# A change to a kernel

A Trainium2 kernel in raw Bass. Each change is traced through the code before it is run; then its result is given, and at the end why.

## The inputs

From the reference program:

~~~python
D_MODEL = 1024
BATCH = 1
SEQ = 512
DEPTH = 2
MEM_LEN = 256
D_FF = 2816
FFN_RES = 0.5
EPS = 1e-6
MIX_W = D_MODEL
CONV_W = D_MODEL // 4
CONV_LEN = 3
HG_HEAD_DIM = 64
HG_W = 3 * D_MODEL // 8
HG_HEADS = HG_W // HG_HEAD_DIM
HG_EXP_CLIP = 80.0
RW_HEAD_DIM = 64
RW_W = MIX_W - CONV_W - HG_W
RW_HEADS = RW_W // RW_HEAD_DIM
RW_DECAY_RANK = 64
RW_A_RANK = 64
RW_G_RANK = 128
RW_PROJ = 3 * RW_W + RW_DECAY_RANK + RW_A_RANK + RW_G_RANK
RW_SPLITS = (RW_W, 2 * RW_W, 3 * RW_W, 3 * RW_W + RW_DECAY_RANK, 3 * RW_W + RW_DECAY_RANK + RW_A_RANK)
RW_DECAY_SCALE = 0.606531
RW_GN_EPS = 64e-5
CONV_PROJ = 3 * CONV_W
HG_PROJ = 4 * HG_W
IN_W = CONV_PROJ + HG_PROJ + RW_PROJ
CHUNK = 64
XA_HEADS = 4
XA_HEAD_DIM = D_MODEL // XA_HEADS
DEPTH_2 = 1
A_HEADS = 4
A_QK_DIM = 64
A_V_DIM = 2 * A_QK_DIM
B_HEADS = 4
B_HEAD_DIM = 64
DILATED_PATTERNS = ((128, 1), (512, 4), (2048, 16))
DILATED_BLK = 128
C_HEADS = 4
C_HEAD_DIM = 64
IDX_HEADS = 8
IDX_DIM = 64
TOPK_MAX = 256
def setup_inputs(seed=0):
    out = dict(first_inputs(seed))
    for name, value in second_inputs(seed + 1).items():
        if name != "x":
            out[name + "_2"] = value
    return out
def setup_inputs(seed=0):
    import zlib
    import numpy as np
    out = dict(_drawn_inputs(seed))
    spreads = {}
    factors = {'conv_b': 3.071,
     'hgrn_lb_logits': 6.726,
     'hgrn_norm': 4.168,
     'rwkv_k_k': 6.96,
     'rwkv_ln_w': 4.694,
     'xattn_norm': 8.0,
     'mem_norm': 7.561,
     'ffn2_norm': 3.686,
     'lam_q1_2': 5.905,
     'lam_k1_2': 5.002,
     'norm_mem_2': 5.256,
     'norm_memkv_2': 3.691,
     'conv_b_2': 11.724,
     'lam_q2_2': 3.824,
     'lam_k2_2': 3.001}
    for name, (base, spread) in spreads.items():
        noise = np.random.default_rng([zlib.crc32(name.encode()), seed]).standard_normal(out[name].shape)
        drawn = base * np.exp(spread * noise) if base else spread * noise
        out[name] = jnp.asarray(drawn.astype(out[name].dtype))
    for name, factor in factors.items():
        out[name] = (out[name] * factor).astype(out[name].dtype)
    return out
~~~

## The kernel

This version passes the check below. Parts that the changes do not touch are left out, as marked.

~~~python
from contextlib import ExitStack, contextmanager
import math
import numpy as np
import concourse.bass as bass
from concourse import mybir
F32 = mybir.dt.float32
F32R = mybir.dt.float32r
I32 = mybir.dt.int32
ALU = mybir.AluOpType
ACT = mybir.ActivationFunctionType
AX = mybir.AxisListType
P = 128
D = 1024
S = 512
# ... lines 15 to 19 left out
C = 64
# ... lines 21 to 33 left out
LEVELS = (1, 2, 4, 8, 16, 32)
# ... lines 35 to 64 left out
    two = lambda m: np.concatenate([m, m], 0).astype(np.float32)
# ... lines 66 to 95 left out
        first, last = min(s.num for s in sems), max(s.num for s in sems)
# ... lines 97 to 106 left out
class Core:
    def __init__(self, nc, held):
        self.nc = nc
        at = (nc.sbuf_base + 31) // 32 * 32
# ... lines 111 to 157 left out
        self.ps = held.enter_context(nc.psum_tensor("ps", [P, 8, 512], F32))
        self.loaded = [held.enter_context(nc.semaphore(f"loaded{j}")) for j in range(RING)]
        self.n_loaded = [0] * RING
        self.rows = nc.dram_tensor("bias_rows", (HEADS, REACH), F32, kind="Internal").ap()
# ... lines 162 to 164 left out
    def c(self, name):
        return self.const[:, CONST[name][0]:CONST[name][0] + CONST[name][1]]
    def v1(self, name, k):
        at = self.layer * NV1 + VEC1[name][0] + k
# ... lines 169 to 173 left out
    def load_block(self, sp, j, block):
        rows, row, width = block
# ... lines 176 to 180 left out
def rms_norm(core, src, gain, n_tok=S, dst=None, parts=None):
# ... lines 182 to 185 left out
    with stage(nc, "squared", "summed", "rooted", "inverted", "scaled", "upper", "lower") as (
# ... lines 187 to 205 left out
        def _(dve):
# ... lines 207 to 209 left out
            for k in range(KD):
                to = whole[:, k, :] if parts else dst(k)
# ... lines 212 to 217 left out
class Stream:
    def __init__(self, core, halved, parted, used):
        self.core, self.halved, self.parted, self.used = core, halved, parted, used
        self.plan, self.values = [], []
        self.slot, self.before = [], []
    def add(self, part):
# ... lines 224 to 232 left out
        core, total = self.core, len(self.plan)
# ... lines 234 to 240 left out
        core.ahead = []
# ... lines 242 to 247 left out
        core, j, width = self.core, self.slot[n], self.plan[n][2]
# ... lines 249 to 253 left out
        core, j, width = self.core, self.slot[n], self.plan[n][2]
# ... lines 255 to 259 left out
    def some(self, pe, n, tiles, x, out, ready=None, aside=None, opens=True, closes=True):
        core, j = self.core, self.slot[n]
        pe.wait_ge(self.parted, n + 1)
        for k in tiles:
# ... lines 264 to 268 left out
            hi, lo = core.w_hi[j][:, k * P:(k + 1) * P], core.w_lo[j][:, k * P:(k + 1) * P]
# ... lines 270 to 294 left out
        self.core, self.sems = core, dict(zip(names, sems))
# ... lines 296 to 300 left out
        base = self.given[name]
# ... lines 302 to 306 left out
        self.base, self.no = phase.take("squared", KD), phase.take("summed", 1)
# ... lines 308 to 311 left out
        ph, core = self.phase, self.phase.core
# ... lines 313 to 317 left out
        ph, core = self.phase, self.phase.core
# ... lines 319 to 328 left out
        ph, core = self.phase, self.phase.core
# ... lines 330 to 332 left out
        ph, core = self.phase, self.phase.core
# ... lines 334 to 336 left out
        ph, core = self.phase, self.phase.core
# ... lines 338 to 347 left out
        self.columns = phase.core.small[:, 104:108]
    def scalar(self, act, k):
        super().scalar(act, k)
        ph, core = self.phase, self.phase.core
# ... lines 352 to 355 left out
        ph, core = self.phase, self.phase.core
# ... lines 357 to 365 left out
        ph, core = self.phase, self.phase.core
# ... lines 367 to 369 left out
        ph, core = self.phase, self.phase.core
# ... lines 371 to 376 left out
        ph, core = self.phase, self.phase.core
# ... lines 378 to 380 left out
        ph, core = self.phase, self.phase.core
        act.wait_ge(ph["step"], 2)
        act.activation(core.total2, core.total2, ACT.Sqrt, bias=core.eps(),
                       scale=1.0 / D).then_inc(ph["rooted2"], 1)
# ... lines 385 to 389 left out
        ph, core = self.phase, self.phase.core
# ... lines 391 to 398 left out
        ph, core = self.phase, self.phase.core
# ... lines 400 to 405 left out
        core = self.phase.core
# ... lines 407 to 424 left out
        self.phase, self.core, self.blocks, self.banks, self.norm = phase, phase.core, its_blocks, banks, norm
# ... lines 426 to 454 left out
        self.base = phase.take("mixed", self.pairs)
# ... lines 456 to 481 left out
        ph, core, p = self.phase, self.core, self.base + i // 2
        self.done(dve, i)
        ps = core.ps[:, self.bank(i), :]
# ... lines 485 to 496 left out
class ConvGated(Part):
# ... lines 498 to 500 left out
        self.base = phase.take("raw_in", self.n)
# ... lines 502 to 541 left out
    def taps(self, dve, i):
        ph, n = self.phase, self.base + i
        raw, to = self.raw[:, n % 4, :], self.conv[:, n % 4, :]
# ... lines 545 to 554 left out
        ph, core, k = self.phase, self.core, p - self.base // 2
# ... lines 556 to 559 left out
        ph, core, n = self.phase, self.core, self.base + i
# ... lines 561 to 580 left out
        self.base, self.first_banks = phase.take("added", KD), first_banks
# ... lines 582 to 598 left out
        ph, core = self.phase, self.core
# ... lines 600 to 612 left out
        self.base = phase.take(self.told, self.n)
# ... lines 614 to 631 left out
class Values(Part):
    def __init__(self, phase, its_blocks, x, tok_tiles, dst, bank_of, columns, columned, first_banks=None):
        super().__init__(phase, its_blocks, ())
        self.columns, self.columned = columns, columned
        self.x, self.tok_tiles, self.dst, self.bank_of, self.first_banks = x, tok_tiles, dst, bank_of, first_banks
        self.base = phase.take("copied", 2 * tok_tiles)
    def tensor_all(self, pe):
        ph, core = self.phase, self.core
        for n in range(self.n):
# ... lines 641 to 645 left out
            for t in range(self.tok_tiles):
                out = core.ps[:, self.bank_of(g, t), :]
                for k in range(2):
                    x_hi, x_lo = [x[:, 2 * b + k, t * P:(t + 1) * P] for x in self.x]
                    hi, lo = (a[slot][:, k * 512:(k + 1) * 512] for a in (core.w_hi, core.w_lo))
# ... lines 651 to 654 left out
    def vector_all(self, dve, beside=None):
# ... lines 656 to 667 left out
class MixIn(Project):
    slots, AHEAD, LORA = 3, 2, 3
    def __init__(self, phase, io, layer, norm, first_banks):
        core = phase.core
# ... lines 672 to 693 left out
        ph, core = self.phase, self.core
# ... lines 695 to 729 left out
        ph, core = self.phase, self.core
# ... lines 731 to 791 left out
    def vector_aside(self, dve, i, link):
        ph, core, p = self.phase, self.core, self.core.big
# ... lines 794 to 821 left out
                dve.tensor_tensor_scan(three(self.b)[:, m], core.c("runs"), three(self.t2)[:, m], 0.0, ALU.mult,
                                       ALU.add).then_inc(ph["cum"], 1)
# ... lines 824 to 846 left out
        if i in (18, 20):
# ... lines 848 to 850 left out
            for back in (1, 2):
                to = acc[:, n, back:S]
# ... lines 853 to 860 left out
class Recurrence:
    TURN_V, TURN_K, SCORES, UPDATES, INSIDE, ACROSS = 9, 10, 11, 12, 24, 25
    def __init__(self, phase, mix):
        core = phase.core
        self.phase, self.core, self.mix = phase, core, mix
# ... lines 866 to 878 left out
        at = (4 * m + c // 2) % 8 * C
        return self.core.ps[half(h), 4 + c % 2 + m // 2 * 2, at:at + C]
    def tensor(self, pe, i):
        ph, ps = self.phase, self.core.ps
# ... lines 883 to 896 left out
        if n is not None and not late:
# ... lines 898 to 905 left out
            for m, h, c in SYSTEMS:
                cols = slice(c * C, (c + 1) * C)
# ... lines 908 to 935 left out
        ph, ps = self.phase, self.core.ps
# ... lines 937 to 956 left out
    def differences(self, dve, n):
        ph, size = self.phase, LEVELS[n]
        cut = lambda a: a.rearrange("p (n s t) -> p n s t", s=2, t=size)
# ... lines 960 to 965 left out
    def form(self, dve, n):
        ph = self.phase
        cut = lambda a: a.rearrange("p (n s t) -> p n s t", s=2, t=LEVELS[n])
# ... lines 969 to 972 left out
    def pick(self, dve, n):
        ph, ps = self.phase, self.core.ps
# ... lines 975 to 980 left out
        size = LEVELS[n - 1] if n else C
# ... lines 982 to 984 left out
        for bank in range(4):
            to = later(self.att[:, bank * 384:(bank + 1) * 384])
# ... lines 987 to 989 left out
    def vector(self, dve, i, link):
# ... lines 991 to 998 left out
        row = lambda a, m: a[:, m * S:(m + 1) * S]
# ... lines 1000 to 1006 left out
        if 22 <= i < 25:
            m = i - 22
            dve.tensor_tensor_scan(row(self.state, m), row(self.falls, m), row(self.core.scr[:, 3, :], m), 0.0, ALU.mult,
                                   ALU.add).then_inc(ph["h_carried"], 1)
# ... lines 1011 to 1014 left out
class Select:
# ... lines 1016 to 1020 left out
        core = phase.core
        self.phase, self.core = phase, core
# ... lines 1023 to 1041 left out
        at = (i - self.SCORES) * self.PER_BLOCK
        return range(at, at + self.PER_BLOCK) if 0 <= at < self.n_parts else ()
    def tensor(self, pe, i):
        ph, core, ps = self.phase, self.core, self.core.ps
# ... lines 1046 to 1062 left out
        ph, ps = self.phase, self.core.ps
# ... lines 1064 to 1070 left out
    def vector(self, dve, i):
        ph, core, n_rounds = self.phase, self.core, TOPK // 8
# ... lines 1073 to 1077 left out
        for n in self.now(i):
# ... lines 1079 to 1087 left out
            else:
                dve.scalar_tensor_tensor(work, part, weight, work, ALU.mult, ALU.add).then_inc(ph["weighed_up"], 1)
        maxed, out = [[ph[f"{name}{k}"] for k in range(3)] for name in ("maxed", "out")]
        if i == self.ROUNDS:
            dve.wait_ge(ph["weighed_up"], self.n_parts)
            for k in range(1, QT):
                at = self.work[:, k - 1, k * P:(k + 1) * P]
                dve.tensor_tensor(at, at, core.c("behind"), ALU.add).then_inc(ph["hidden_behind"], 1)
        n = i - self.ROUNDS
        if 0 <= n < n_rounds:
# ... lines 1098 to 1103 left out
            for k in range(1, QT):
                row = self.work[:, k - 1, 0:(k + 1) * P]
                dve.wait_ge(maxed[k - 1], n + 1)
                dve.match_replace(row, self.best[:, k - 1, :], row, TAKEN).then_inc(out[k - 1], 1)
        if n == n_rounds - 1:
            for k in range(1, QT):
                row = self.work[:, k - 1, 0:(k + 1) * P]
                dve.wait_ge(out[k - 1], n_rounds)
                dve.tensor_scalar(row, row, -2e38, NEG, ALU.is_ge, ALU.mult).then_inc(ph["left_over"], 1)
# ... lines 1113 to 1142 left out
class Memory:
    def __init__(self, phase, dram, gain):
        self.phase, self.core, self.dram, self.gain = phase, phase.core, dram, gain
# ... lines 1146 to 1149 left out
        self.row, self.columns = self.core.big[:, 18, 0:MEM], self.core.big[:, 18, MEM:MEM + 2]
# ... lines 1151 to 1155 left out
    def vector_joins(self, dve):
        ph = self.phase
        dve.wait_ge(ph["mem_squared"], 1)
        for n, half_width in enumerate((4 * MEM, 2 * MEM, MEM)):
            if n:
                dve.wait_ge(ph["mem_joined"], n)
            dve.tensor_tensor(self.squares[:, 0:half_width], self.squares[:, 0:half_width],
                              self.squares[:, half_width:2 * half_width], ALU.add).then_inc(ph["mem_joined"], 1)
    def tensor_sum(self, pe):
        ph, ps = self.phase, self.core.ps
# ... lines 1166 to 1188 left out
class Attend:
    def __init__(self, phase, q, mk, mv, parts, n_projected, n_copied):
        self.phase, self.core, self.q, self.mk, self.mv, self.parts = phase, phase.core, q, mk, mv, parts
# ... lines 1192 to 1202 left out
        ph, ps = self.phase, self.core.ps
# ... lines 1204 to 1215 left out
        ph, ps = self.phase, self.core.ps
# ... lines 1217 to 1224 left out
        ph, ps = self.phase, self.core.ps
# ... lines 1226 to 1262 left out
        ph, ps = self.phase, self.core.ps
# ... lines 1264 to 1303 left out
        ph, ps = self.phase, self.core.ps
# ... lines 1305 to 1309 left out
    def take_turned(self, act, h, k):
        ph = self.phase
        act.wait_ge(ph["turned"], 2 * h + k + 1)
        act.activation(self.prob_t[:, h % 2, k, :], self.core.ps[:, self.turned_bank(h, k), :],
                       ACT.Copy).then_inc(ph["turned_out"], 1)
    def upper(self, act, h, d):
        ph, n = self.phase, 2 * h + d
        act.wait_ge(ph["gathered_o"], n + 1)
        act.activation(self.parts[0][:, n, :], self.core.ps[:, self.gathered_bank(h, d), :],
                       ACT.Copy).then_inc(ph["o_upper"], 1)
# ... lines 1320 to 1348 left out
class GroupNorm:
    EARLY, LATE = (0, 1, 2, 3, 4), (5, 6, 7)
    def __init__(self, phase):
        core = phase.core
        self.phase, self.core = phase, core
# ... lines 1354 to 1375 left out
    def vector_first(self, dve, m):
        if m < 3:
            dve.wait_ge(self.phase["y_meant"], m + 1)
            dve.scalar_tensor_tensor(self.y[:, m], self.core.ps[:, m, :], -1.0 / C, self.y[:, m], ALU.mult,
                                     ALU.add).then_inc(self.phase["y_centred"], 1)
# ... lines 1381 to 1383 left out
    def vector_last(self, dve):
        ph, core, y = self.phase, self.core, self.y
# ... lines 1386 to 1390 left out
        for m in range(3):
            dve.wait_ge(ph["y_scaled"], m + 1)
            dve.scalar_tensor_tensor(y[:, m], y[:, m], core.v1("ln_b", m), self.bonus[:, m], ALU.add,
                                     ALU.add).then_inc(ph["y_shifted"], 1)
# ... lines 1395 to 1400 left out
        core = phase.core
        self.phase, self.core = phase, core
# ... lines 1403 to 1443 left out
class Mixed:
    BEGUN = 4
    def __init__(self, phase, late):
        self.phase, self.core, self.late = phase, phase.core, late
        self.order = late.EARLY + late.LATE
    def upper(self, act, k):
        act.activation(self.core.xa[0][:, k, :], self.core.y[:, k, :], ACT.Copy).then_inc(self.phase["y_upper"], 1)
# ... lines 1451 to 1487 left out
    def tensor_all(self, pe, out, aside):
        st, late, ready = self.phase.stream, self.late, self.ready(pe)
        to = lambda i: self.core.ps[:, out.bank(i), :]
# ... lines 1491 to 1508 left out
        core = phase.core
# ... lines 1510 to 1512 left out
        at = phase.given["hidden"]
# ... lines 1514 to 1530 left out
class MemoryBlock:
    def __init__(self, phase, w_mixed, dram, w_q, w_k, w_v, w_o, layer, norm, gain_m, then, late):
        core, big = phase.core, phase.core.big
        self.phase, self.core = phase, core
# ... lines 1535 to 1540 left out
        self.keys = Project(phase, weights(w_k), (0, 1, 2, 3), None, lambda k: (core.mem_hi[:, k, :], core.mem_lo[:, k, :]),
                            lambda i: mk[:, i, :], MEM, source=self.memory.ready,
                            first_banks=lambda pe, i: pe.wait_ge(phase["added"], (6, 7, 8, 5)[i]), root=self.memory.row,
# ... lines 1544 to 1602 left out
def half(h):
    return slice(C * h, C * h + C)
# ... lines 1605 to 1607 left out
def by_head(ps, base, m, h, c, n=1):
    q, r = divmod(c, 2)
# ... lines 1610 to 1613 left out
        at = (4 * m + q) * 2
        last = pe.matmul(core.ps[:, bank, at:at + 2], squares[:, q * P:(q + 1) * P], core.c("pair")[:, 0:P:C],
                         start=True, stop=True)
# ... lines 1617 to 1625 left out
    at = ((h * 4 + c // 2) * 3 + m) * C
    return att[half(c % 2), at:at + C]
def chunk_updates(pe, ps, done, left, right, base):
    for m in range(3):
        for q in range(NCH // 2):
            for h, r in CORNERS:
                at = slice((2 * m + h) * C, (2 * m + h + 1) * C)
# ... lines 1633 to 1635 left out
def take_updates(act, ps, kv, taken, base):
    dst = kv.rearrange("p f (b q r) -> p b q r f", b=2, r=2)
    for bank in range(4):
        r, b = divmod(bank, 2)
        act.activation(dst[:, b, :, r, :], ps[:, base + bank, 0:384].rearrange("p (q f) -> p q f", q=2),
                       ACT.Copy).then_inc(taken, 1)
# ... lines 1642 to 1645 left out
def rwkv(core, layer):
    nc, ps, big = core.nc, core.ps, core.big
# ... lines 1648 to 1663 left out
    with stage(nc, "step", "squared", "summed", "rooted", "inverted", "spread", "rated", "bonus_sum", "shifted",
# ... lines 1665 to 1677 left out
        def _(dve):
            link = chain(dve, step)
            for m in range(3):
                dve.tensor_tensor_scan(three(cum_w)[:, m], core.c("runs"), three(log_w)[:, m], 0.0, ALU.mult,
                                       ALU.add).then_inc(cum, 1)
# ... lines 1683 to 1688 left out
            for m in range(3):
                link(dve.tensor_scalar(three(prod)[:, m], three(gate_a)[:, m], -1.0, core.v1("k_a", m), ALU.add, ALU.mult))
            link(dve.scalar_tensor_tensor(k, prod, 1.0, k, ALU.add, ALU.mult))
# ... lines 1692 to 1727 left out
        def _(pe):
# ... lines 1729 to 1757 left out
            for n, (src, _, ready, count) in enumerate(turns):
# ... lines 1759 to 1771 left out
        def _(act):
            for m in range(3):
                act.activation(o_sq[:, m, :], o[:, m, :], ACT.Square).then_inc(o_squared, 1)
            act.activation(core.y[:, 0:2, :], big[:, 0:2, :], ACT.Copy).then_inc(moved, 1)
# ... lines 1776 to 1787 left out
            for m in range(3):
                act.wait_ge(low_rank, m + 4)
                act.activation(three(g)[:, m], ps[:, 6 + m % 2, :], ACT.Copy).then_inc(opened, 1)
            for t in range(16):
                act.wait_ge(turned, t + 1)
                act.activation(turns[t // 4][1][:, t % 4, :], ps[:, TURN_BANKS[t % len(TURN_BANKS)], 0:384],
                               ACT.Copy).then_inc(turned_out, 1)
    n_t, ka, rb, rk, inv = s[2], s[3], s[4], s[5], s[7]
    inv_t = a[8]
    wide = lambda w: ps[:, :, 0:384].rearrange("p b (m w t) -> p w b m t", m=3, w=2)[:, w]
    place = lambda buf: buf.rearrange("p (b m t) -> p b m t", b=8, m=3)
    many = lambda mask, n, k=None: mask.unsqueeze(1).unsqueeze(1).to_broadcast([P, n, k or 24 // n, C])
    sizes = LEVELS[1:]
    n_merge = len(sizes)
    xs = [a[6], a[7]]
    with stage(nc, "made", "masked", "made_i", "inverse", "made_it", "inverse_t", "eyed", "blank", "made_x", "took_x",
               "made_v", "took_v", "made_tt", "took_tt", "made_k", "masked_k") as (
            block, made, masked, made_i, inverse, made_it, inverse_t, eyed, blank, made_x, took_x, made_v, took_v, made_tt,
# ... lines 1806 to 1812 stand in the diff
        col = lambda w, n12: slice(w * U3 // 2 + n12 * C, w * U3 // 2 + (n12 + 1) * C)
        n_of = lambda h, r, n12: n_t[half(r), col(h, n12)]
        x_of = lambda x, h, r, n12: x[half(r ^ h), col(r, n12)]
        inv_of = lambda h, r, n12: inv[half(r), col(h ^ r, n12)]
        inv_t_of = lambda h, r, n12: inv_t[half(r ^ h), col(h, n12)]
        both = lambda buf, g: buf.rearrange("p (r n t) -> p r n t", r=2, t=C)[:, :, groups[g][0]:groups[g][1]]
        two_banks = lambda bank, g: ps[:, bank + 2 * g:bank + 2 * g + 2, 0:(groups[g][1] - groups[g][0]) * C].rearrange(
# ... lines 1820 to 1832 stand in the diff
                                         ar[half(h), :, m, 2 * q + r], start=True, stop=True)
                last.then_inc(made_k, 1)
            for q in range(NCH // 2):
                for m in range(3):
                    for h, r in CORNERS:
                        c = 2 * q + r
                        last = pe.matmul(ps[half(r), 2 * q + h, 128 * m:128 * (m + 1)], chunks(b_hat)[half(h), m, c, :],
                                         ar[half(h), :, m, c], start=True, stop=True)
                last.then_inc(made, 1)
            pe.wait_ge(masked, 4)
            for n12 in range(12):
                q, m = divmod(n12, 3)
                for h, r in CORNERS:
                    bank, cols = beside(0, h ^ r, n12)
                    last = pe.matmul(ps[half(r), bank, cols], ar[half(h), 0, m, 2 * q + r], chunks(b_hat)[half(h), m, 2 * q + r, :],
# ... lines 1848 to 1850 left out
            for n12 in range(12):
                q, m = divmod(n12, 3)
                for h, r in CORNERS:
                    bank, cols = at(4 + 2 * h, n12)
                    last = pe.matmul(ps[half(r ^ h), bank, cols], chunks(b_hat)[half(h), m, 2 * q + r, :],
                                     ar[half(h), 0, m, 2 * q + r], start=True, stop=True)
            last.then_inc(made_it, 1)
            for n in range(n_merge):
                x, more, here, there = xs[n % 2], n < n_merge - 1, base(n), base(n + 1)
                for g, (lo, hi) in enumerate(groups):
                    if n:
                        pe.wait_ge(took_v, 2 * (n - 1) + g + 1)
                    else:
                        pe.wait_ge(inverse, g + 1)
                    for n12 in range(lo, hi):
                        for h, r in ((0, 0), (0, 1), (1, 0), (1, 1)):
                            bank, cols = beside(here, r, n12)
                            last = pe.matmul(ps[half(r ^ h), bank, cols], n_of(h, r, n12), inv_of(h, r, n12), start=True, stop=True)
# ... lines 1869 to 1880 stand in the diff
                                bank, cols = beside(there, h ^ r, n12)
# ... lines 1882 to 1899 stand in the diff
                                      inv_t[half(1 - r), U3 // 2 + lo * C:U3 // 2 + hi * C], start=True, stop=False)
                    for g, (lo, hi) in enumerate(groups):
                        pe.wait_ge(took_x, 2 * n + g + 1)
                        for n12 in range(lo, hi):
                            for h, r in ((0, 0), (0, 1), (1, 1), (1, 0)):
                                bank, cols = at(there + 2 * h, n12)
# ... lines 1906 to 1911 stand in the diff
                act.activation(buf.rearrange("p (n t) -> p n t", t=C),
# ... lines 1913 to 1921 stand in the diff
        def _(dve):
            def with_k(n):
                q, h = divmod(n, 2)
# ... lines 1925 to 1931 stand in the diff
                dve.tensor_tensor(pair_of(n_t, q), made_pair(0, q), many(core.c("before"), 2, 3), ALU.mult).then_inc(masked, 1)
                dve.tensor_tensor(pair_of(rb, q), made_pair(1, q), many(core.c("upto"), 2, 3), ALU.mult).then_inc(masked, 1)
            dve.wait_ge(made_i, 1)
            dve.wait_ge(eyed, 1)
            for g, (lo, hi) in enumerate(groups):
                mask = core.c("odd").bitcast(I32).unsqueeze(1).unsqueeze(1).to_broadcast([P, 2, hi - lo, C])
                dve.copy_predicated(both(inv, g), mask, two_banks(0, g)).then_inc(inverse, 1)
            dve.wait_ge(made_it, 1)
            dve.wait_ge(eyed, 2)
            for h in range(2):
                mask = core.c("lev")[:, 0:C].bitcast(I32).unsqueeze(1).to_broadcast([P, 12, C])
                dve.copy_predicated(of_head(inv_t, h).rearrange("p (n t) -> p n t", t=C), mask,
                                    row(4 + 2 * h, 0, 12).rearrange("p (n t) -> p n t", t=C)).then_inc(inverse_t, 1)
            for n, size in enumerate(sizes):
                more, here, there = n < n_merge - 1, base(n), base(n + 1)
                mask = core.c("low")[:, n * 32:(n + 1) * 32].rearrange("p (k t) -> p k t", t=size)
                if n == 1:
                    dve.wait_ge(eyed, 2)
                for g, (lo, hi) in enumerate(groups):
                    dve.wait_ge(made_x, 2 * n + g + 1)
# ... lines 1952 to 1972 stand in the diff
    y = a[5]
    head = lambda m, h: slice((2 * m + h) * C, (2 * m + h + 1) * C)
    with stage(nc, "blank", "started", "first_v", "solved", "joined", "read_out", "updated", "out_0", "taken_s", "taken_1",
               "taken_v", "scaled_w", "grown_r", "taken_kv", "state_0", "state_1", "step_0", "step_1", "crossed",
               "y_done") as (
            block, blank, started, first_v, solved, joined, read_out, updated, out_0, taken_s, taken_1, taken_v, scaled_w,
            grown_r, taken_kv, state_0, state_1, step_0, step_1, crossed, y_done):
        solved_at = lambda base, m, h, c: ps[half(c % 2), base + 2 * h + c // 4,
                                             (c // 2 % 2 * 3 + m) * C:(c // 2 % 2 * 3 + m + 1) * C]
# ... lines 1982 to 2000 left out
        def _(pe):
# ... lines 2002 to 2005 left out
            solve(0, inv_t, lambda m, h, c: token(a_n, m, h, c), started)
            solve(4, ka, lambda m, h, c: token(v_n, m, h, c), first_v)
            pe.wait_ge(taken_s, 2)
            for b in range(2):
                for h, r in CORNERS:
                    pe.matmul(ps[half(h), 2 * r + b, 0:384].rearrange("p (n t) -> p n t", t=C), core.c("eye")[half(r), :],
                              core.c("eye")[half(r), :].unsqueeze(1).to_broadcast([C, 6, C]), start=True, stop=False)
# ... lines 2013 to 2017 left out
            solve(4, inv_t, lambda m, h, c: att_of(q1, m, h, c), solved)
# ... lines 2019 to 2039 left out
            for c in range(1, NCH):
                for h, there, made in ((0, state_0, step_0), (1, state_1, step_1)):
                    pe.wait_ge(there, c)
# ... lines 2043 to 2058 left out
        def _(act):
            for dst, made, taken in ((q1, first_v, taken_1), (from_v, solved, taken_v)):
                act.wait_ge(made, 1)
                for h in range(2):
                    act.activation(of_head(dst, h), solved_of(4, h), ACT.Copy).then_inc(taken, 1)
            act.wait_ge(updated, 1)
            act.wait_ge(blank, 1)
            for h, there in ((0, state_0), (1, state_1)):
                act.activation(state[half(h), 1, :, h * C:(h + 1) * C], m3(ps[half(h), 4, 0:192]), ACT.Copy).then_inc(there, 1)
            to = kv.rearrange("p (b q r) f -> p b q r f", b=2, r=2)
            for r, b, q0, n in ((1, 0, 0, 2), (0, 0, 1, 1), (0, 1, 0, 2), (1, 1, 0, 1)):
                act.activation(to[:, b, q0:q0 + n, r, :],
                               ps[:, 4 + 2 * r + b, q0 * 192:(q0 + n) * 192].rearrange("p (q f) -> p q f", q=n),
                               ACT.Copy).then_inc(taken_kv, 1)
            act.wait_ge(out_0, 1)
            act.wait_ge(crossed, 1)
            for m in range(2):
                act.activation(apart(three(y)[:, m]), tile_out(m), ACT.Copy).then_inc(y_done, 1)
        @block.vector
        def _(dve):
# ... lines 2079 to 2082 left out
            to = onto_state.rearrange("p (b q r) f -> p b q r f", b=2, r=2)
            for r, b, q0, n in ((1, 0, 0, 2), (0, 0, 1, 1), (0, 1, 0, 2), (1, 1, 0, 1)):
                before = 4 * b + 2 * q0 + r - 1
                dve.tensor_tensor(
                    to[:, b, q0:q0 + n, r, :].rearrange("p q (m e) -> p q m e", m=3),
# ... lines 2088 to 2091 left out
            for m in range(3):
                to = ar[:, 1, m].rearrange("p (q r) t -> p r q t", r=2)
                dve.tensor_tensor(to, to, tile_out(m), ALU.add).then_inc(grown_r, 1)
# ... lines 2095 to 2099 left out
            for c in range(1, NCH - 1):
                for h, there, made in ((0, state_0, step_0), (1, state_1, step_1)):
                    dve.wait_ge(made, c)
                    dve.tensor_tensor(state[half(h), c + 1, :, h * C:(h + 1) * C], m3(kv[half(h), c, :]),
                                      m3(ps[half(h), 4 + h, 0:192]), ALU.add).then_inc(there, 1)
# ... lines 2105 to 2112 left out
def block2_attention(core):
    nc, ps, big = core.nc, core.ps, core.big
# ... lines 2115 to 2131 left out
    with stage(nc, "scored", "topped", "exped", "inverted", "shared", "turned", "turned_out", "gathered",
# ... lines 2133 to 2136 left out
        def _(pe):
# ... lines 2138 to 2155 left out
            def gather(n):
# ... lines 2157 to 2161 left out
                for k in range(i + 1):
                    cols = slice(k * P, (k + 1) * P)
                    if apart[n]:
                        for w in range(2):
                            at = (2 * A_HEADS + h + w - 4) * C
                            last = pe.matmul(ps[half(w), bank, 0:P], v_n[:, k, at:at + C], turned_sb[:, (t + w) % 4, cols],
                                             start=(k == 0), stop=(k == i))
                    else:
                        last = pe.matmul(ps[:, bank, 0:P], v_n[:, k, h * P:(h + 1) * P], turned_sb[:, t % 4, cols],
# ... lines 2171 to 2182 left out
        def _(dve):
            def turn_of(n, done):
# ... lines 2185 to 2189 left out
                if new:
# ... lines 2191 to 2196 left out
                    if h >= 8 and i:
                        dve.wait_ge(scored, 2 * (n + 1))
                        dve.tensor_tensor(kept, s, unpicked[:, i - 1, 0:width].unsqueeze(1).to_broadcast([P, 2, width]),
                                          ALU.add).then_inc(picked, 1)
# ... lines 2201 to 2203 left out
                    for w in range(2):
                        dve.wait_ge(scored, 2 * n + w + 1)
                        dve.tensor_tensor_reduce(kept[:, w], s[:, w], bias[:, h + w if apart[n] else h, (QT - 1 - i) * P:S],
                                                 -C ** -0.5, 3e38, ALU.add, ALU.min,
                                                 stats[:, n % 4, w, 0:1]).then_inc(topped, 1)
                if done is not None:
                    dve.wait_ge(inverted, done + 1)
                    if apart[done]:
                        for w, p in enumerate((first, second)):
                            dve.tensor_scalar(p, p, stats[:, done % 4, w, 2:3], None, ALU.mult).then_inc(shared, 1)
                    else:
# ... lines 2215 to 2218 left out
                        dve.scalar_tensor_tensor(first, second, stats[:, done % 4, 1, 2:3], first, ALU.mult,
                                                 ALU.add).then_inc(shared, 1)
# ... lines 2221 to 2227 left out
        def _(act):
# ... lines 2229 to 2236 left out
            def store(n):
                h, i = units[n]
                act.wait_ge(gathered, n + 1)
                to = h if h < 4 else 4 + (h - 4) // 2
                act.activation(out[:, to, i * P:(i + 1) * P], ps[:, 6 + n % 2, 0:P], ACT.Copy).then_inc(stored, 1)
            exps(0)
            exps(1)
            for n in range(len(units)):
# ... lines 2245 to 2247 left out
                for t in range(n_turns[n], n_turns[n + 1]):
                    act.wait_ge(turned, t + 1)
                    act.activation(turned_sb[:, t % 4, 0:(i + 1) * P], ps[:, 4 + t % 2, 0:(i + 1) * P],
                                   ACT.Copy).then_inc(turned_out, 1)
# ... lines 2252 to 2258 left out
    at = layer * NV1 + VEC1[name][0]
# ... lines 2260 to 2262 left out
        core = Core(nc, held)
# ... lines 2264 to 2271 left out
def setup(core, io):
# ... lines 2273 to 2275 left out
    with stage(core.nc, "const_in", "vec1_in", "vec2_in", "resid_in", "lam_in", "reach_in", "table_in", "flags_in") as (
            block, *there):
        @block.sync
        def _(sp):
            sp.dma_start(core.resid[:, :, :], io["x"]).then_inc(there[3], 16)
            sp.dma_start(core.vec2[:, :], io["vec2"]).then_inc(there[2], 16)
            sp.dma_start(core.vec1[:, :].rearrange("p (l n) -> p l n", l=L),
                         io["vec1"].rearrange("l p n -> p l n")).then_inc(there[1], 16)
            sp.dma_start(core.const[:, :], io["const"]).then_inc(there[0], 16)
            sp.dma_start(lam[0:64, 0:4], io["lam"]).then_inc(there[4], 16)
            sp.dma_start(reach_in, io["reach"]).then_inc(there[5], 16)
            sp.dma_start(table[0:32], io["rel_bias"]).then_inc(there[6], 16)
            sp.dma_start(table[32:34], io["flags"]).then_inc(there[7], 16)
            for j in range(KEPT):
                core.ahead.append(core.load_block(sp, j, (io["ffn1_in"], j, KD * P)))
            for sem in there:
# ... lines 2292 to 2295 left out
    with stage(core.nc, "step", "shifted", "exped", "prod", "summed", "weighed", "bias_made", "bias_copied") as (
# ... lines 2297 to 2340 left out
        def _(act):
            act.wait_ge(bias_made, 1)
            act.activation(bias_rows, core.ps[0:HEADS, 1:3, :].rearrange("p b x -> p (b x)")[:, 0:REACH],
                           ACT.Copy, scale=C ** 0.5).then_inc(bias_copied, 1)
# ... lines 2345 to 2349 left out
    core = phase.core
# ... lines 2351 to 2385 left out
    nc, last = core.nc, layer == L - 1
# ... lines 2387 to 2466 left out
        last = Norm(phase, v2("final2"), core.xb)
# ... lines 2468 to 2507 left out
def _layout(a):
# ... lines 2509 to 2530 left out
    cut = lambda lo, hi: w[..., lo:hi]
# ... lines 2532 to 2559 left out
~~~

## The check

Each version is built for the chip and then run in the instruction-level simulator with its race detector on. The run must end, and the outputs must be finite and agree with the reference within bounds. A version can fail by a data race, a semaphore race, a deadlock, NaN or inf, wrong values, a read of memory that it has not written, or a refusal by the build. The simulator fills memory that was never written with NaN and refuses most reads of bytes that still belong to an earlier tile.

## Change 1, to the kernel above

~~~diff
--- before.py
+++ after.py
@@ -1806,7 +1806,7 @@
             took_tt, made_k, masked_k):
         pair_of = lambda buf, q: place(buf).rearrange("p (h q) m t -> p q h m t", h=2)[:, q]
         made_pair = lambda w, q: ps[:, 2 * q:2 * q + 2, 0:384].rearrange("p h (m w t) -> p w h m t", m=3, w=2)[:, w]
-        groups, parts_t = ((0, 8), (8, 12)), ((0, 16), (16, 24))
+        groups = (0, 8), (8, 12)
         base = lambda n: 4 * (n % 2)
         at = lambda bank, n12: (bank + n12 // 8, slice(n12 % 8 * C, n12 % 8 * C + C))
         beside = lambda bank, w, n12: (bank + w + n12 // 8 * 2, slice(n12 % 8 * C, n12 % 8 * C + C))
@@ -1820,13 +1820,14 @@
             "p r (n t) -> p r n t", t=C)
         row = lambda bank, lo, hi: ps[:, bank + lo // 8:bank + (hi + 7) // 8, :].rearrange("p b t -> p (b t)")[:, 0:(hi - lo) * C]
         of_head = lambda t, h: t[:, h * U3 // 2:(h + 1) * U3 // 2]
+        k_bank = lambda n: base((n + 1) // 2) + 3
         cut = lambda a, side, size: a.rearrange("p r n (k s t) -> p r n k s t", s=2, t=size)[:, :, :, :, side]
         columns = lambda t, side, size: t.rearrange("p (k s t) -> p k s t", s=2, t=size)[:, :, side]
         @block.tensor
         def _(pe):
             def with_k(n):
                 q, h = divmod(n, 2)
-                bank = base(n // 2) + 3
+                bank = k_bank(n)
                 for m in range(3):
                     for r in range(2):
                         last = pe.matmul(ps[half(r), bank, 128 * m:128 * (m + 1)], chunks(k_hat)[half(h), m, 2 * q + r, :],
@@ -1869,12 +1870,24 @@
                     last.then_inc(made_x, 1)
                 pe.wait_ge(blank, n + 1)
                 if n:
-                    pe.wait_ge(took_tt, 2 * n)
-                    pe.wait_ge(masked_k, 4 * n)
+                    if n >= 2:
+                        pe.wait_ge(masked_k, 4 * n - 4)
+                    with_k(2 * n - 2)
+                    for g, (lo, hi) in enumerate(groups):
+                        if g:
+                            pe.wait_ge(masked_k, 4 * n - 2)
+                        for n12 in range(lo, hi):
+                            for h, r in ((0, 0), (0, 1), (1, 0), (1, 1)):
+                                bank, cols = beside(there, h, n12)
+                                last = pe.matmul(ps[half(r ^ h), bank, cols], inv_of(h, r, n12), core.c("eye")[half(r), :],
+                                                 start=True, stop=True)
+                        last.then_inc(made_tt, 1)
                 else:
                     pe.wait_ge(inverse_t, 2)
                 if more:
                     for g, (lo, hi) in enumerate(groups):
+                        if n:
+                            pe.wait_ge(took_tt, 2 * (n - 1) + g + 1)
                         pe.wait_ge(took_x, 2 * n + g + 1)
                         for n12 in range(lo, hi):
                             for h, r in ((0, 0), (0, 1), (1, 1), (1, 0)):
@@ -1882,18 +1895,10 @@
                                 last = pe.matmul(ps[half(r), bank, cols], inv_t_of(h, r, n12), x_of(x, h, r, n12), start=True,
                                                  stop=True)
                         last.then_inc(made_v, 1)
-                    with_k(2 * n)
-                    for lo, hi in parts_t:
-                        for n24 in range(lo, hi):
-                            h, n12 = divmod(n24, 12)
-                            bank, cols = at(here, n24)
-                            for r in range(2):
-                                last = pe.matmul(ps[half(r ^ h), bank, cols], x_of(x, h, r, n12), inv_t_of(h, r, n12), start=True,
-                                                 stop=True)
-                        last.then_inc(made_tt, 1)
-                    pe.wait_ge(masked_k, 4 * n + 2)
-                    with_k(2 * n + 1)
+                    if n:
+                        with_k(2 * n - 1)
                 else:
+                    pe.wait_ge(took_tt, 2 * n)
                     for r in range(2):
                         for j, (lo, hi) in enumerate(groups):
                             pe.matmul(ps[half(r), there + 2 + j, 0:(hi - lo) * C], core.c("eye")[half(1 - r), :],
@@ -1906,6 +1911,7 @@
                                 last = pe.matmul(ps[half(r), bank, cols], x_of(x, h, r, n12), inv_t_of(h, r, n12), start=(h == 0),
                                                  stop=(h == 0 or n12 == hi - 1))
                     last.then_inc(made_tt, 2)
+                    with_k(2 * n - 1)
         @block.scalar
         def _(act):
             for buf in (inv, inv_t):
@@ -1913,9 +1919,17 @@
                                core.c("eye").unsqueeze(1).to_broadcast([P, U3 // C, C]), ACT.Copy).then_inc(eyed, 1)
             for n, size in enumerate(sizes):
                 if n >= 2:
-                    act.wait_ge(made_tt, 2 * (n - 1))
+                    for g in range(2):
+                        act.wait_ge(made_tt, 2 * (n - 2) + g + 1)
+                        act.activation(cut(both(inv_t, g), 1, sizes[n - 2]), cut(two_banks(base(n), g), 1, sizes[n - 2]),
+                                       ACT.Copy).then_inc(took_tt, 1)
+                    act.wait_ge(made_v, 2 * (n - 1))
                 zeros = core.c("eye")[:, 0:1].unsqueeze(1).to_broadcast([P, U3 // 2 // size, size])
                 act.activation(columns(xs[n % 2], 1, size), zeros, ACT.Copy, scale=0.0).then_inc(blank, 1)
+            for g in range(2):
+                act.wait_ge(made_tt, 2 * (n_merge - 2) + g + 1)
+                act.activation(cut(both(inv_t, g), 1, sizes[-2]), cut(two_banks(base(n_merge), g), 1, sizes[-2]),
+                               ACT.Copy).then_inc(took_tt, 1)
             act.wait_ge(made_tt, 2 * n_merge)
             act.activation(of_head(inv_t, 1), row(base(n_merge) + 2, 0, 12), ACT.Copy).then_inc(took_tt, 1)
         @block.vector
@@ -1925,7 +1939,7 @@
                 dve.wait_ge(made_k, n + 1)
                 for w, (buf, mask) in enumerate(((ka, "before"), (rk, "upto"))):
                     dve.tensor_tensor(place(buf)[:, 4 * h + q],
-                                      ps[:, base(n // 2) + 3, 0:384].rearrange("p (m w t) -> p w m t", m=3, w=2)[:, w],
+                                      ps[:, k_bank(n), 0:384].rearrange("p (m w t) -> p w m t", m=3, w=2)[:, w],
                                       core.c(mask).unsqueeze(1).to_broadcast([P, 3, C]), ALU.mult).then_inc(masked_k, 1)
             for q in range(NCH // 2):
                 dve.wait_ge(made, q + 1)
@@ -1952,21 +1966,20 @@
                     dve.tensor_tensor(cut(both(xs[n % 2], g), 0, size), cut(two_banks(here, g), 0, size),
                                       mask.unsqueeze(1).unsqueeze(1).to_broadcast([P, 2, hi - lo, 32 // size, size]),
                                       ALU.mult).then_inc(took_x, 1)
+                if n:
+                    with_k(2 * n - 2)
                 if more:
                     for g in range(2):
                         dve.wait_ge(made_v, 2 * n + g + 1)
                         to = cut(both(inv, g), 0, size)
                         dve.tensor_tensor(to, to, cut(two_banks(there, g), 0, size), ALU.add).then_inc(took_v, 1)
-                    with_k(2 * n)
-                    for g, (lo, hi) in enumerate(parts_t):
-                        dve.wait_ge(made_tt, 2 * n + g + 1)
-                        to = columns(inv_t[:, lo * C:hi * C], 1, size)
-                        dve.tensor_tensor(to, to, columns(row(here, lo, hi), 1, size), ALU.add).then_inc(took_tt, 1)
-                    with_k(2 * n + 1)
+                    if n:
+                        with_k(2 * n - 1)
                 else:
                     dve.wait_ge(made_tt, 2 * n_merge)
                     to = columns(of_head(inv_t, 0), 1, size)
                     dve.tensor_tensor(to, to, columns(row(there, 0, 12), 1, size), ALU.add).then_inc(took_tt, 1)
+                    with_k(2 * n - 1)
     q1, from_v, from_state, onto_state = a[6], a[7], n_t, inv.rearrange("p (c f) -> p c f", c=NCH)
     kv = a[8].rearrange("p (c f) -> p c f", c=NCH)
     state = spare[:, 0:NCH * 384].rearrange("p (c m f) -> p c m f", c=NCH, m=3)
~~~

### Trace

1. Hunks in order.
- h1 drops `parts_t`.
- h2 adds `k_bank(n) = base((n+1)//2)+3`, and `with_k` on the PE uses it.
- h3, at PE trips n≥1: waits `masked_k`, runs `with_k(2n-2)`, and transposes `inv` through the identity into the `there` banks, raising `made_tt` once per group.
- h4: the v matmuls wait `took_tt` per group. The old `x_of`/`inv_t_of` update of the transpose goes for n<4, and `with_k(2n-1)` follows v.
- h5: the last trip waits `took_tt, 2 * n` and ends with `with_k(2n-1)`.
- h6: ACT copies the transposes into `inv_t`, and its blanking of `xs` waits `made_v` instead of `made_tt`.
- h7, h8: DVE reads `k_bank(n)`, reorders `with_k`, and no longer adds into `inv_t` except at the end.

2. Names. `parts_t` has no remaining printed use: its two loops go in h4 and h8. `k_bank` is defined before the engine functions and uses only `base`. `sizes` is (2,4,8,16,32) and `n_merge` is 5, so n runs 0..4 and base alternates 0,4,0,4,0.

3. Coverage of `with_k`. PE calls 0,1 at n=1; 2,3 at n=2; 4,5 at n=3; 6 and then, after the final merge, 7 at n=4. DVE calls the same sequence. All eight occur in order, and `made_k, n + 1` counts match. Banks for 0..7 are 3,7,7,3,3,7,7,3. At trip n, call 2n-2 uses `there`+3 and call 2n-1 uses `here`+3.

4. Is bank `there`+3 free for `with_k(2n-2)`?
- n=1, bank 3: its last user was x(0) group 1, read by DVE under `took_x` 2. The v(0) group 1 wait `took_x, 2 * n + g + 1` already required 2.
- n=2, bank 7: x(1) was read under `took_x` 4, then `with_k(1)` wrote it. `masked_k, 4 * n - 4` = 4 requires calls 0 and 1, at two increments each, to be consumed.
- n=4, bank 7: the wait is 12, which is calls 0..5.

The counts agree.

5. Is it free again for transpose group 1? This group uses `there`+2 and `there`+3. `masked_k, 4 * n - 2` gives 2, 6, 10, 14, exactly the calls through 2n-2. Group 0 uses `there` and `there`+1, last holding x(n-1), whose readers finished before v(n-1). So a transpose write never meets a DVE read in its bank.

6. Does the transpose compute `inv_t`? The lhsT is `inv_of(h, r, n12)` = `inv[half(r), col(h ^ r, n12)]`, the rhs is `core.c("eye")[half(r), :]`, both on the same 64 partitions. The output is 64x64 at `half(r ^ h)` in bank `there`+h plus 2 for n12≥8. `both(inv_t, g)` has its r axis over column halves, matched with the bank axis of `two_banks`. The block thus lands at `inv_t[half(r^h), col(h, n12)]`, which is `inv_t_of(h, r, n12)`. Layout is right.

7. Does copying only side 1 suffice? A merge at `size` adds v into side-0 columns of `inv`; x is masked by "low", so the changed block has second-half rows and first-half columns. Transposed, only second-half columns change: `cut(..., 1, size)`. Other elements of those columns are plain transposes of unchanged values, so a copy instead of an add keeps them. ACT at n copies the transpose made by PE at n-1, which contains the merge of n-2, and uses `sizes[n - 2]`. Bank: PE's `there` is base(n), and ACT reads `base(n)`. For n=2: size 2, bank 0. For n=4: size 8, bank 0. After the loop: `sizes[-2]`=16, base(5)=4, PE trip 4's `there`. These agree.

8. Counts on `made_tt` and `took_tt`. PE raises 1,2 at n=1 up to 7,8 at n=4, then +2 to reach 10. ACT waits 1,2; 3,4; 5,6; 7,8; and 10. PE's v(n) waits `took_tt, 2 * (n - 1) + g + 1`: 1,2 at n=1; 5,6 at n=3; the last trip waits 8. ACT alone supplies those 8. DVE's and ACT's final increments follow `made_tt` 10, which follows PE's wait for 8, so no foreign increment can meet a wait.

9. Is `inv` stable while PE transposes it? PE trip n waited `took_v` for both groups in the x loop, so the merge of n-1 is finished. DVE's next write waits `made_v, 2 * n + g + 1`, signalled after the transposes. The Trainium skill's TensorE page states that matmuls start and complete in program order, so that increment covers the earlier reads.

10. Is `inv_t` safe under ACT writes? v(n-1) is its previous PE reader and precedes transpose n, whose `made_tt` ACT awaits. The first ACT copy follows DVE's `copy_predicated`, through `inverse_t, 2` on PE at n=0. DVE's final add waits `made_tt` 10, after all eight ACT copies; ACT's own final overwrite is ordered by the same chain.

11. Could `xs` be blanked too early? At n=2 ACT waits `made_v` 2, the end of v(0), the only reader of `xs[0]` now that the old update is gone. At n=3 it is 4, at n=4 it is 6. DVE's `took_x(n)` waits `made_x`, which PE raises after seeing blank n, so it cannot cross the blanking of n-2. The blanking of trip n and `took_x(n)` touch opposite sides.

12. Deadlock, by hand. At n=1 PE needs blank 2, which ACT gives without waiting. `with_k(0)` raises `made_k`; DVE, past `took_x` 4, masks it; PE transposes group 1. ACT at n=2 copies both, giving `took_tt` 2. v(1) runs, ACT sees `made_v` 2 and blanks, DVE adds, PE runs `with_k(1)`. PE trip 2 needs `took_v` 4, blank 3 and `masked_k` 4, all reachable. At n=4: blank 5 after ACT's copies 5,6 and `made_v` 6, then `masked_k` 12 and 14. ACT leaves its loop, copies 7,8, and PE finishes. DVE waits `made_tt` 10 before `with_k(7)`, and PE issues `with_k(7)` after that increment. No cycle appears.

13. PSUM collisions. v(n) group 0 writes `there`, `there`+1 while ACT may still read group 1 in +2, +3: different banks. `with_k(2n-1)` enters `here`+3 after v required `took_x` 2n+2. Trip n+1's x writes wait `took_v`. The Trainium skill's PSUM page warns that different row tiles may not write one bank and quadrant together. For the transposes, bank h with output half r^h always has row tile r, and each half of a bank gets just one row tile. Switches to v in the same bank pass through `took_tt`, and from `with_k` through `masked_k`.

14. Accumulation. Every transpose uses `start=True, stop=True` and closes before the final group opens at banks 6,7, after `took_tt` 8. The following `start=(h == 0)` matmuls clear banks 4,5 only. `with_k(7)` clears bank 3.

15. Operand legality. ACT reads PSUM and writes SBUF; the views have the bank axis, the merged (n k) axis and t, and DVE already takes the same views. All 128 partitions and all group columns were written before the copy. The buffers' dtype lines are left out.

16. Weighing. No fault was found. The riskiest new access is ACT's copy into `inv_t` between PE's v(n-1) and v(n). `act.wait_ge(made_tt, 2 * (n - 2) + g + 1)` closes one side and `pe.wait_ge(took_tt, 2 * (n - 1) + g + 1)` the other. The forecast is that the check passes.

Verdict before the run: it passes the check (chance of passing: 90 in 100).

### Result

The version passed the check. It also gave the right result on a Trainium2 chip.

## Why change 1 passed

A near version failed with a data race:

~~~text
PsumBankConflict: PSUM bank conflict (core 0): PE WRITE(ps) and the earlier PE WRITE(ps) both use PSUM bank 2, partitions 64-95, and nothing orders them: the earlier instruction is PE instruction #3243 and engine PE is only synchronized with PE instructions through #3155. PSUM collision: two Tensor Engine matmuls from different row tiles (stationary operands at SBUF partitions 64 and 0, tiling mode 64x64) write the same PSUM bank quadrant (partitions 64-127 and 64-127) without ordering. The PE array runs different row tiles of one tiling mode concurrently; on trn2 this is NRT error 1004 (PSUM_COLLISION) at 4 or more fp32 columns per matmul and silently wrong sums at 1-2 columns.
[cut]
~~~

From that version to this one (the hunks that bear on the fault; 9 others are left out):

~~~diff
--- before.py
+++ after.py
@@ -1821,8 +1821,5 @@
         row = lambda bank, lo, hi: ps[:, bank + lo // 8:bank + (hi + 7) // 8, :].rearrange("p b t -> p (b t)")[:, 0:(hi - lo) * C]
         of_head = lambda t, h: t[:, h * U3 // 2:(h + 1) * U3 // 2]
-        turned_at = lambda bank, h, n12: (bank + h, slice(n12 * C, (n12 + 1) * C)) if n12 < 8 else (
-            bank + 2, slice((4 * h + n12 - 8) * C, (4 * h + n12 - 7) * C))
-        turned_of = lambda bank, g: (ps[:, bank:bank + 2, :].rearrange("p r (n t) -> p r n t", t=C) if g == 0 else
-                                     ps[:, bank + 2, :].rearrange("p (r n t) -> p r n t", r=2, t=C))
+        k_bank = lambda n: base((n + 1) // 2) + 3
         cut = lambda a, side, size: a.rearrange("p r n (k s t) -> p r n k s t", s=2, t=size)[:, :, :, :, side]
         columns = lambda t, side, size: t.rearrange("p (k s t) -> p k s t", s=2, t=size)[:, :, side]
@@ -1874,14 +1871,16 @@
                 pe.wait_ge(blank, n + 1)
                 if n:
+                    if n >= 2:
+                        pe.wait_ge(masked_k, 4 * n - 4)
                     with_k(2 * n - 2)
-                    for lo, hi in groups:
+                    for g, (lo, hi) in enumerate(groups):
+                        if g:
+                            pe.wait_ge(masked_k, 4 * n - 2)
                         for n12 in range(lo, hi):
                             for h, r in ((0, 0), (0, 1), (1, 0), (1, 1)):
-                                bank, cols = turned_at(there, h, n12)
+                                bank, cols = beside(there, h, n12)
                                 last = pe.matmul(ps[half(r ^ h), bank, cols], inv_of(h, r, n12), core.c("eye")[half(r), :],
                                                  start=True, stop=True)
                         last.then_inc(made_tt, 1)
-                    pe.wait_ge(masked_k, 4 * n - 2)
-                    with_k(2 * n - 1)
                 else:
                     pe.wait_ge(inverse_t, 2)
~~~

The easiest place to break was the new transpose of `inv`. Its matmul writes `ps[half(r ^ h), bank, cols]` from a stationary operand on `half(r)`. The partitions 64-127 of an output are therefore written from row tile 64 when h=0, r=1 and from row tile 0 when h=1, r=0. `bank, cols = beside(there, h, n12)` makes the bank depend on h, so the two row tiles never meet in one bank half.

In the near version, `turned_at` sent n12 of 8 and above to `bank + 2` for both h. Where `there` is 0 that is bank 2, and the only separation was by column. The message names bank 2, partitions 64-127 and stationary operands at 64 and 0. It does not name the lines; the likely pair is (0, 1) and (1, 0) at one n12.

The rule comes from the message and from the Trainium skill's PSUM page: different row tiles of one tiling mode may not write one bank quadrant unordered, and disjoint columns do not help.

Using `there`+3 as well puts group 1 where `with_k(2n-2)` writes. `pe.wait_ge(masked_k, 4 * n - 2)` keeps those apart, with 2, 6, 10 and 14 for n=1 to 4.

The trace in hindsight. The forecast was right. Step 13 decided it: "each half of a bank gets just one row tile" is the property that the near version lost.

Step 1 is false in places: "h5: the last trip waits `took_tt, 2 * n`" stands in the fourth hunk, and the per-group `took_tt` wait credited to h4 stands in the third.

Step 13's "after v required `took_x` 2n+2" fails at n=4, which has no v; there the final merge's `took_x` wait, reaching 10, orders `with_k(7)`.

The counts recomputed in steps 3, 4, 5, 8 and 11 hold. The pass settles deadlock, semaphore order and values, and the chip run gave the right result. Step 15 left the buffers' dtype open, as those lines are left out; the build accepted them.

To carry over. When a change adds matmuls on 64-row tiles or repacks their outputs to save a PSUM bank, list for each bank and output half the stationary operand's start partition. Two different row tiles of one tiling mode there need an order between them, even at disjoint columns.
